# A change to a kernel

A Trainium2 kernel in Tile for eight cores. Each change is traced through the code before it is run; then its result is given, and at the end why.

## The inputs

From the reference program:

~~~python
D_MODEL = 1024
BATCH = 1
SEQ = 1024
DEPTH = 2
CTX_LEN = 256
GRID_W = 64
BLOCK = 128
WINDOW = 128
ROPE_BASE = 10000.0
EPS = 1e-6
NEG_INF = -1e30
H_A = 8
HKV_A = 2
G_A = H_A // HKV_A
HD_A = 64
SCALE_A = HD_A ** -0.5
H_B = 8
Q_LORA = 384
KV_LORA = 256
NOPE_B = 64
ROPE_B = 32
V_B = 64
SCALE_B = (NOPE_B + ROPE_B) ** -0.5
W_C = 512
CONV_K = 3
W_BRANCH = 512
IN_SIZES = (H_A * HD_A, HKV_A * HD_A, HKV_A * HD_A, W_BRANCH,
            Q_LORA, KV_LORA, ROPE_B, W_BRANCH,
            W_C, W_C, W_C, W_BRANCH,
            D_MODEL, D_MODEL, D_MODEL)
D_IN = sum(IN_SIZES)
kernel_name = "hybrid_gated_branch_diffusion_trunk"
_drawn_inputs = setup_float32
def setup_float32(seed: int = 0) -> dict:
    key = jax.random.key(0)
    ks = jax.random.split(key, 17)
    f32 = jnp.float32
    def nrm(k, shape, scale):
        return jax.random.normal(k, shape, f32) * scale
    return {
        "x": nrm(ks[0], (BATCH, SEQ, D_MODEL), 1.0),
        "c": nrm(ks[1], (BATCH, D_MODEL), 1.0),
        "ctx": nrm(ks[2], (BATCH, CTX_LEN, D_MODEL), 1.0),
        "c_ctx": nrm(ks[3], (D_MODEL,), 1.0),
        "w_mod": nrm(ks[4], (DEPTH, D_MODEL, 3 * D_MODEL), 0.5 * D_MODEL ** -0.5),
        "b_mod": nrm(ks[5], (DEPTH, 3 * D_MODEL), 0.01),
        "g_pre": 1.0 + nrm(ks[6], (DEPTH, D_MODEL), 0.05),
        "g_post": 1.0 + nrm(ks[7], (DEPTH, D_MODEL), 0.05),
        "w_in": nrm(ks[8], (DEPTH, D_MODEL, D_IN), D_MODEL ** -0.5),
        "sink": nrm(ks[9], (DEPTH, H_A), 1.0),
        "g_qa": 1.0 + nrm(ks[10], (DEPTH, Q_LORA), 0.05),
        "w_qb": nrm(ks[11], (DEPTH, Q_LORA, H_B * (NOPE_B + ROPE_B)), Q_LORA ** -0.5),
        "g_kva": 1.0 + nrm(ks[12], (DEPTH, KV_LORA), 0.05),
        "w_kvb": nrm(ks[13], (DEPTH, KV_LORA, H_B * (NOPE_B + V_B)), KV_LORA ** -0.5),
        "conv_w": nrm(ks[14], (DEPTH, CONV_K, W_C), CONV_K ** -0.5),
        "w_branch": nrm(ks[15], (DEPTH, 3, W_BRANCH, D_MODEL), W_BRANCH ** -0.5),
        "w_o": nrm(ks[16], (DEPTH, D_MODEL, D_MODEL), D_MODEL ** -0.5),
    }
def setup_float32(seed=0):
    import zlib
    import numpy as np
    out = dict(_drawn_inputs(seed))
    spreads = {}
    factors = {'b_mod': 3.01, 'g_post': 2.71, 'sink': 8.0, 'g_qa': 8.0, 'g_kva': 8.0}
    for name, (base, spread) in spreads.items():
        noise = np.random.default_rng([zlib.crc32(name.encode()), seed]).standard_normal(out[name].shape)
        drawn = base * np.exp(spread * noise) if base else spread * noise
        out[name] = jnp.asarray(drawn.astype(out[name].dtype))
    for name, factor in factors.items():
        out[name] = (out[name] * factor).astype(out[name].dtype)
    return out
def setup_inputs():
    return {k: jnp.asarray(v).astype(jnp.bfloat16) for k, v in setup_float32(0).items()}
~~~

## The kernel

This version passes the check below. Parts that the changes do not touch are left out, as marked.

~~~python
import numpy as np
import ml_dtypes
import concourse.bass as bass
from concourse import mybir
from concourse.kernels.custom_comms.mesh import tile_mesh_allgather_device, tile_mesh_alltoall_device
F16 = mybir.dt.float16
BF = mybir.dt.bfloat16
F32 = mybir.dt.float32
ALU = mybir.AluOpType
ACTF = mybir.ActivationFunctionType
AX = mybir.AxisListType.X
GROUPS = [list(range(8))]
EPS = 1e-6
TK = 160
NW = 8
O_LK = 0
O_QL = 320
O_KR = 800
O_KA = 960
O_VA = 1120
O_VAC = 1248
O_H = 1280
FR = 1312
# ... lines 24 to 40 left out
    tab = np.zeros((8, 128, 416), np.float32)
# ... lines 42 to 49 left out
        S = np.concatenate([np.tile(sb[:, t], (2, 1)), np.zeros((32, 32))], 1)
# ... lines 51 to 61 left out
    for hh in range(2):
# ... lines 63 to 79 left out
def kernel(tc, ins, outs):
    nc = tc.nc
    V, A, P, T = nc.vector, nc.scalar, nc.gpsimd, nc.tensor
# ... lines 83 to 101 left out
    with es:
        cp = es.enter_context(tc.tile_pool(name="const", bufs=1))
        wp = es.enter_context(tc.tile_pool(name="wring", bufs=NW))
        ap = es.enter_context(tc.tile_pool(name="act", bufs=1))
        sp = es.enter_context(tc.tile_pool(name="scr", bufs=2))
        pmm = es.enter_context(tc.tile_pool(name="pmm", bufs=2, space=bass.MemoryType.PSUM))
        pS = es.enter_context(tc.tile_pool(name="pS", bufs=4, space=bass.MemoryType.PSUM))
        pT = es.enter_context(tc.tile_pool(name="pT", bufs=1, space=bass.MemoryType.PSUM))
        pY = es.enter_context(tc.tile_pool(name="pY", bufs=1, space=bass.MemoryType.PSUM))
        es.enter_context(tc.manual_schedule())
        def mmt():
            return pmm.tile([128, 512], F32, name="mm", tag="mm")
        def smt():
            return pS.tile([128, 512], F32, name="S", tag="S")
# ... lines 116 to 153 left out
        def wload(l, c0, n=512, gate=None):
# ... lines 155 to 183 left out
        def wload_rest(l, W, gate_at, gate):
# ... lines 185 to 194 left out
            def wbload(i):
                t = wp.tile([128, 4, 1024], BF, name="w", tag="w")
                src = ins["w_branch"][l, i].rearrange("(k p) c -> p k c", p=128)
# ... lines 198 to 202 left out
            src = ins["w_o"][l].rearrange("(k p) c -> p k c", p=128)
# ... lines 204 to 208 left out
        tab = cp.tile([128, 416], F32, name="tab")
        nc.sync.dma_start(out=tab[:], in_=tab_d[bass.ds(pid_sp, 1), :, :].rearrange("o p f -> (o p) f"))
        Er = cp.tile([64, 128], F32, name="Er")
        nc.sync.dma_start(out=Er[:], in_=E_d[:, :])
        perm = cp.tile([128, 128], F16, name="perm")
# ... lines 214 to 221 stand in the diff
        V.memset(ones32[:], 1.0)
        every = ap.tile([128, 10, FR], F16, name="every")
        pt = pT.tile([128, 512], BF, name="pt", tag="T")
        T.transpose(pt[:, 0:16], crow[:], idbf[0:16, 0:16])
        cT = pt[:, 0:16]
# ... lines 227 to 232 left out
        V.tensor_copy(out=sc4[:, 0:2, :], in_=sc[:].rearrange("p (c k) -> p c k", c=2))
        V.tensor_tensor(sc4[:, 2:4, :], sc[:].rearrange("p (c k) -> p c k", c=2), sc4[:, 0:2, :], ALU.subtract)
        mymod = sp.tile([4, 2, 384], F32, name="mymod", tag="u", bufs=1)
        allmod = [ap.tile([96, 128], F32, name="allmod%d" % i) for i in range(2)]
        state = {}
        def mod_part(l):
            ps = mmt()
# ... lines 240 to 245 stand in the diff
            def __init__(self, out, src, stream, **pat):
                self.out, self.src, self.pat = out, src, pat
                self.cm = tc.collective(replica_groups=GROUPS, shared_outs=[out], sems=1, stream=stream)
                self.cc = self.cm.__enter__()
            def send(self):
                (recv,) = self.cc.sems
                inc = self.cc.remote_dma_broadcast_einops(self.out, self.src, remote_sem=recv, **self.pat)
                self.cc.wait_inc(recv, inc, acquire=[self.out])
                self.cm.__exit__(None, None, None)
# ... lines 255 to 257 left out
        xT = ap.tile([128, 8, TK], F32, name="xT")
        for (src, n, off) in ((xin, 128, 0), (cin, 32, 128)):
            pt = pT.tile([128, 8, n], BF, name="pt", tag="T")
# ... lines 261 to 263 left out
        pt = pT.tile([128, 512], BF, name="pt", tag="T")
# ... lines 265 to 267 left out
        V.tensor_copy(out=vec[:], in_=pt[:, 0:90])
        cw = cp.tile([128, 2, 3, 4], F32, name="cw")
        V.tensor_copy(out=cw[:].rearrange("p a b c -> p (a b c)"), in_=pt[:, 128:152])
# ... lines 271 to 275 left out
        gkva = vec[:, 86:90]
        modc = cp.tile([128, 2, 24, 2], F32, name="modc")
        av = cp.tile([128, 2, 8, 2], F32, name="av")
        gg = cp.tile([128, 2, 8, 2], F32, name="gg")
        def mod_cols(l):
            ps = mmt()
            T.matmul(ps[:, 0:48], lhsT=allmod[l][:], rhs=sel[:], start=True, stop=True)
            V.tensor_tensor(modc[:, l, :, :], ps[:, 0:48].rearrange("p (g c) -> p g c", c=2),
                            bmod[:, l, :].unsqueeze(2).broadcast_to([128, 24, 2]), ALU.add)
            V.scalar_tensor_tensor(av[:, l], modc[:, l, 8:16, :], 1.0,
                                   gpre[:, l, :].unsqueeze(2).broadcast_to([128, 8, 2]), ALU.add, ALU.mult)
            V.tensor_tensor(gg[:, l], modc[:, l, 16:24, :],
                            gpost[:, l, :].unsqueeze(2).broadcast_to([128, 8, 2]), ALU.mult)
# ... lines 289 to 295 stand in the diff
                T.matmul(st[:, 0:n], lhsT=ones[:], rhs=sq[:, k, 0:n], start=(k == 0), stop=(k == nk - 1))
# ... lines 297 to 305 stand in the diff
        def parts(a, b):
            r = []
            if a < 128:
                r.append((0, a, min(b, 128)))
            if b > 128:
                r.append((1, max(a, 128), b))
# ... lines 312 to 321 stand in the diff
                        if c == 0 and k % 2 == 1:
                            A.activation(o, x_, ACTF.Identity, bias=modc[:, l, k, c:c + 1], scale=av[:, l, k, c:c + 1])
                        else:
                            V.tensor_scalar(o, x_, av[:, l, k, c:c + 1], modc[:, l, k, c:c + 1], ALU.mult, ALU.add)
        def lat_mm(l, W, h, mine, a, b, N):
# ... lines 327 to 330 left out
            for k in range(8):
# ... lines 332 to 335 left out
                T.matmul(psA[0:64, 2 * n:3 * n], lhsT=W["kr"][:, k, :], rhs=h[:, k, a:b], start=False, stop=sp_,
                         skip_group_check=True)
# ... lines 338 to 341 left out
        def lat_norm(l, mine, st):
# ... lines 343 to 345 left out
            R = sp.tile([64, TK], F32, name="R", tag="R")
# ... lines 347 to 376 left out
        def akv_c(l, W, h, mine):
            ps = mmt()
            wkv = W["kv"]
            for k in range(8):
                T.matmul(ps[:, 0:32], lhsT=wkv[:, k, 256:384], rhs=h[:, k, 128:160], start=(k == 0), stop=(k == 7))
            for k in range(8):
                T.matmul(ps[:, 32:64], lhsT=wkv[:, k, 384:512], rhs=h[:, k, 128:160], start=(k == 0), stop=(k == 7))
            A.copy(mine[:, O_KA + 128:O_KA + 160], ps[:, 0:32])
            A.copy(mine[:, O_VAC:O_VAC + 32], ps[:, 32:64])
            mh = mine[:, O_H:O_H + 32].rearrange("p (k c) -> p k c", c=4)
            P.tensor_copy(out=mh[:, :, 2:4], in_=h[:, :, 128:160:31])
# ... lines 388 to 393 left out
        units = []
        debt = [0.0]
        def fill(us):
            debt[0] += us
            while units and debt[0] > 0.3 * units[0][0]:
                c, f = units.pop(0)
                f()
                debt[0] -= c
        def fill_all():
            fill(1e9)
            debt[0] = 0.0
        h = ap.tile([128, 8, TK], F16, name="h", tag="h")
        mine = ap.tile([128, FR], F16, name="mine", tag="mine")
        P.memset(mine[0:64, O_KR:O_KR + TK], 0.0)
        rs = h_stats(0, TK)
# ... lines 409 to 413 left out
        lat_cc = Gather(every[:, 1:9, :], mine[:], "lat", repeat="R p f -> S p R f")
# ... lines 415 to 428 left out
        nsink = cp.tile([128, 16], F32, name="nsink")
        msk = cp.tile([128, 256], BF, name="msk")
        nc.sync.dma_start(out=msk[:], in_=msk_d[bass.ds(pid_sp, 1), :, :].rearrange("o p f -> (o p) f"))
        id32 = cp.tile([128, 128], F32, name="id32")
        dma(id32[:], id32_d[:, :])
        wload_rest(0, W0, "zc", state["mine0"])
        W1 = wload_lat(1)
# ... lines 436 to 441 stand in the diff
            pe = N / 1950.0
            rx = every[:, 1:9, :]
            if l == 0:
                V.tensor_scalar(nsink[:], sinkb[:], -1.0, None, ALU.mult)
            def proj_units(wts, n, rhs, evac, per, cost=None):
                us = []
                box = {}
                for i, (wt, c) in enumerate(wts):
                    def f(i=i, wt=wt, c=c):
                        o = i % per
                        if o == 0:
                            box["ps"] = mmt()
                        ps = box["ps"]
                        for k in range(8):
                            T.matmul(ps[:, o * n:(o + 1) * n], lhsT=wt[:, k, c:c + 128], rhs=rhs[:, k, 0:n],
                                     start=(k == 0), stop=(k == 7))
                        if o == per - 1 or i == len(wts) - 1:
                            evac(i - o, o + 1, ps[:, 0:(o + 1) * n].rearrange("p (i t) -> p i t", i=o + 1))
# ... lines 460 to 472 left out
            def at(shape, name, dt=F16, tag=None):
                return ap.tile(shape, dt, name=name, tag=tag or name)
# ... lines 475 to 488 left out
            szA, szB, szC = at([128, 4, TK], "szA"), at([128, 4, TK], "szB"), at([128, 4, TK], "szC")
            zu = silu_units(W["zb"], szB)
            units.extend(zu[:2])
            units.append((0.2, qa_rot))
            units.extend(zu[2:])
            units.extend(silu_units(W["za"], szA))
            units.extend(silu_units(W["zc"], szC))
            bz = at([128, 4, TK], "bz")
# ... lines 497 to 503 stand in the diff
            latc = at([128, 2, 8, 32], "latc")
            kx = at([128, 8, 128], "kx")
            kc = at([128, 8, 32], "kc")
            P.tensor_copy(out=kc[64:128], in_=rx[64:128, :, O_KR + 128:O_KR + 160])
            P.tensor_copy(out=latc[:], in_=rx[:, :, O_LK:O_LK + 2 * TK].rearrange("p r (k t) -> p k r t", k=2)[:, :, :, 128:160])
# ... lines 509 to 514 left out
            def kproj(r0, rn):
# ... lines 516 to 519 left out
                pv = ps[0:64, 0:rn * TK].rearrange("p (r t) -> p r t", r=rn)
                A.copy(kx[0:64, r0:r0 + rn, :], pv[:, :, 0:128])
                V.tensor_copy(out=kc[0:64, r0:r0 + rn, :], in_=pv[:, :, 128:160])
            def qproj(r0, rn):
# ... lines 524 to 527 left out
                pv = ps[:, 0:rn * N].rearrange("p (r t) -> p r t", r=rn)
# ... lines 529 to 587 left out
            ccs = at([128, 4, 164], "ccs")
# ... lines 589 to 594 left out
            yzA, yzB, yzC = at([128, 4, TK], "yzA"), at([128, 4, TK], "yzB"), at([128, 4, TK], "yzC")
            def conv(i):
                def f():
                    cv = sp.tile([128, 164], F32, name="cv", tag="cv")
                    c1 = cv[:, 1:NC - 1]
                    V.tensor_scalar(c1, zz[:, i, 0:NC - 2], cw[:, l, 0, i:i + 1], None, ALU.mult)
                    for t in (1, 2):
                        V.scalar_tensor_tensor(c1, zz[:, i, t:NC - 2 + t], cw[:, l, t, i:i + 1], c1, ALU.mult, ALU.add)
                    P.tensor_tensor(yzC[:, i, 0:128], cv[:, 1:129], bz[:, i, 0:128], ALU.mult)
# ... lines 604 to 619 stand in the diff
                        if o == 0:
# ... lines 621 to 646 stand in the diff
            lpA = at([128, 8, 2], "lpA", F32)
# ... lines 648 to 659 stand in the diff
                        S = smt()
                        if t >= 8:
                            T.matmul(S[:, 0:256], lhsT=qcf[:, (t - 8) * 128:(t - 7) * 128], rhs=kcf, start=True, stop=True)
                            return S[:, 0:256]
                        q = qxf[:, t * 128:(t + 1) * 128]
                        if c < 2:
                            T.matmul(S[:], lhsT=q, rhs=kxf[:, c * 512:(c + 1) * 512], start=True, stop=True)
                            return S[:]
                        T.matmul(S[:, 0:256], lhsT=q, rhs=kcf, start=True, stop=True)
                        return S[:, 0:256]
                    return f
                kts = list(range(10)) if t < 8 else [8, 9]
                def pv(y, prT):
# ... lines 673 to 677 left out
            def b_finish(t0, n):
                lB = sp.tile([128, 10], F32, name="lB", tag="lB")
                V.tensor_reduce(lB[:, 0:n], lpB[:, t0:t0 + n, :], axis=AX, op=ALU.add)
                rl = sp.tile([128, 10], F32, name="rl", tag="rl")
                V.reciprocal(rl[:, 0:n], lB[:, 0:n])
                y16 = sp.tile([128, 10, 64], F16, name="y16", tag="yA16", bufs=1)
                V.tensor_tensor(y16[:, 0:n, :], y32B[:, t0:t0 + n, :], rl[:, 0:n].unsqueeze(2).broadcast_to([128, n, 64]), ALU.mult)
                pt = pT.tile([64, 8, 128], F16, name="pt", tag="T")
# ... lines 686 to 695 stand in the diff
                    T.transpose(pt[:, kt, :], vcT[:, kt * 4:(kt + 1) * 4, :].rearrange("p r t -> p (r t)"), id16[:])
                V.tensor_copy(out=vctx[:], in_=pt[:])
            def a_job(hh):
                kv, j, b = hh // 4, hh // 2, (hh % 2) * 64
                def c0():
                    S = smt()
# ... lines 702 to 706 left out
                def c1():
                    S = smt()
                    T.matmul(S[:, 0:256], lhsT=qAr[b:b + 64, j, :], rhs=kd[b:b + 64, kv, 384:640], start=True, stop=True)
                    return S[:, 0:256]
                def pv(y, prT):
                    for kt in range(5):
                        vv = vwin[:, kt, kv * 64:(kv + 1) * 64] if kt < 3 else vctx[:, kt - 3, kv * 64:(kv + 1) * 64]
                        T.matmul(y, lhsT=prT[:, kt * 128:(kt + 1) * 128], rhs=vv, start=(kt == 0), stop=(kt == 4))
# ... lines 715 to 736 stand in the diff
                def c0():
                    S = smt()
                    for i in range(4):
                        hh = half * 4 + i
                        b = (hh % 2) * 64
# ... lines 742 to 744 left out
                def pv(y, prT):
# ... lines 746 to 758 left out
                    def done():
                        pz = pY.tile([128, 64], F32, name="y", tag="Y")
                        for i in range(4):
                            b = (i % 2) * 64
                            T.matmul(pz[b:b + 64, (i // 2) * 32:(i // 2) * 32 + 32], lhsT=yc16[:], rhs=id16[:, i * 32:(i + 1) * 32],
                                     start=True, stop=True, tile_position=(0, b))
                        V.tensor_tensor(yzA[:, half * 2:half * 2 + 2, 128:160], pz[:].rearrange("p (i t) -> p i t", i=2),
                                        szA[:, half * 2:half * 2 + 2, 128:160], ALU.mult)
# ... lines 767 to 784 stand in the diff
                    job["m"] = nmc[:, 0:1]
                    return
                m = job.get("nm")
                if m is None:
                    m = sp.tile([128, 1], F32, name="nmt", tag="nmt", bufs=4)[:]
# ... lines 790 to 802 left out
            def job_T(job, t0, n, eng):
                pt = pT.tile([128, 640], F16, name="pt", tag="T")
# ... lines 805 to 813 left out
            def issue(job, n):
# ... lines 815 to 818 left out
                while n > 0 and job["todo"]:
                    S = job["todo"].pop(0)()
# ... lines 821 to 827 left out
            def step(old, mid, nxt, nn):
# ... lines 829 to 835 left out
                y = pY.tile([128, 64], F32, name="y", tag="Y") if old is not None else None
                parts_ = range(0, mid["nT"], 5) if mid is not None else [0]
                for t0 in parts_:
                    if mid is not None:
                        job_T(mid, t0, min(5, mid["nT"] - t0), mid["eng"][t0 // 5])
# ... lines 841 to 856 stand in the diff
                    job["after"] = []
# ... lines 858 to 880 stand in the diff
                    ps = mmt()
                    for i in range(4):
                        for k in range(4):
                            T.matmul(ps[:, i * n:(i + 1) * n], lhsT=W["br"][0][:, k, (c0 + i) * 128:(c0 + i + 1) * 128],
                                     rhs=yzA[:, k, a:b], start=(k == 0), stop=(k == 3))
                    pv = ps[:, 0:4 * n].rearrange("p (i t) -> p i t", i=4)
                    tmp = sp.tile([128, 4, 128], F32, name="mb", tag="mb")
                    tv = tmp[:, :, 0:n]
                    V.scalar_tensor_tensor(tv, tga[:, c0:c0 + 4, a:b], 1.0, pv, ALU.add, ALU.mult)
                    V.tensor_tensor(m16[:, c0:c0 + 4, a:b], macc[:, c0:c0 + 4, a:b], tv, ALU.add)
            if last:
# ... lines 892 to 905 left out
                A.activation(rf[:], s1[:], ACTF.Abs_reciprocal_sqrt, bias=epsb[float(16 * EPS)], scale=1.0 / 1024)
                for c in range(2):
                    sl = slice(c * 512, (c + 1) * 512)
                    t = sp.tile([128, 512], F32, name="tf", tag="u", bufs=1)
                    V.scalar_tensor_tensor(t[:], po[c][:], rf[:], ggrow[:, sl], ALU.mult, ALU.mult)
# ... lines 911 to 924 stand in the diff
                    for i in range(4):
                        for k in range(8):
                            T.matmul(ps[:, i * n:(i + 1) * n], lhsT=W["o"][c0 // 4][:, k, i * 128:(i + 1) * 128],
                                     rhs=m16[:, k, a:b], start=(k == 0), stop=(k == 7))
                    A.activation(sq[:, c0:c0 + 4, 0:n], ps[:, 0:4 * n].rearrange("p (i t) -> p i t", i=4), ACTF.Square)
                    for i in range(4):
                        def f(i=i, c0=c0, ps=ps):
                            A.activation(og[c0 // 4][:, i, 0:n], ps[:, i * n:(i + 1) * n], ACTF.Copy,
                                         scale=gg[:, l, c0 + i, (a >= 128) * 1:(a >= 128) * 1 + 1])
# ... lines 934 to 938 left out
            def out_stats(a, b, sq):
                return rms_stats(sq, 8, o1024, 16 * EPS, b - a)
            def out_res(a, b, og, rs):
                n = b - a
                for c0 in (0, 4):
# ... lines 944 to 973 stand in the diff
            wload_rest(1, W1, "ga", state["mine1"])
            def xtok_unit(k0):
                def f():
                    ps = mmt()
                    for k in range(4):
# ... lines 979 to 994 stand in the diff
        allo = every[:].rearrange("p r f -> p (r f)")[:, 0:8192].bitcast(BF).rearrange("p (r f) -> p r f", r=8)
        tile_mesh_allgather_device(tc, allo, fin[:], "R p f -> S p R f", replica_groups=GROUPS)
        nc.sync.dma_start(out=outs[0][0].rearrange("(r p) d -> p r d", p=128), in_=allo)
~~~

## The check

Each version is built for the chip and then run in the instruction-level simulator with its race detector on. The run must end, and the outputs must be finite and agree with the reference within bounds. A version can fail by a data race, a semaphore race, a deadlock, NaN or inf, wrong values, a read of memory that it has not written, or a refusal by the build. The simulator fills memory that was never written with NaN and refuses most reads of bytes that still belong to an earlier tile. Tile gives a tile its slot at its first write; tiles of one tag take their slots in the order in which the code first writes them, while other ready work may be reordered; a deadlock over slots is found when the kernel is built.

## Change 1, to the kernel above

~~~diff
--- before.py
+++ after.py
@@ -214,8 +214,6 @@
         nc.sync.dma_start(out=perm[:], in_=perm_d[:, :])
         o1024 = cp.tile([128, 128], BF, name="o1024")
         V.memset(o1024[:], 1.0 / 1024)
-        wz = cp.tile([128, 512], BF, name="wz")
-        V.memset(wz[:], 1.0)
         o256 = cp.tile([128, 128], BF, name="o256")
         V.memset(o256[:], 1.0 / 256)
         ones32 = cp.tile([128, 128], F32, name="ones32")
@@ -240,6 +238,7 @@
             for k in range(8):
                 T.matmul(ps[0:4, 0:384], lhsT=sc4[:, :, k], rhs=wm[l][:, k, 0:384], start=(k == 0), stop=(k == 7))
             state["mod"] = V.tensor_copy(out=mymod[:, l, :], in_=ps[0:4, 0:384]).ins.name
+            state["mod%d" % l] = state["mod"]
             tile_mesh_allgather_device(tc, allmod[l][:], mymod[:, l, :], "R c (j p) -> S (R c j) p", sizes={"j": 3},
                                        replica_groups=GROUPS, stream="mod%d" % l)
         class Gather:
@@ -289,7 +288,7 @@
         def warm(n):
             ps = mmt()
             for _ in range(n):
-                T.matmul(ps[:], lhsT=o1024[:], rhs=wz[:], start=True, stop=True)
+                T.matmul(ps[:], lhsT=o1024[:], rhs=o1024[:, 0:1].broadcast_to([128, 512]), start=True, stop=True)
         def rms_stats(sq, nk, ones, eps, n):
             st = mmt()
             for k in range(nk):
@@ -297,9 +296,23 @@
             rs = sp.tile([128, TK], F32, name="rs", tag="rs")
             A.activation(rs[:, 0:n], st[:, 0:n], ACTF.Abs_reciprocal_sqrt, bias=epsb[float(eps)])
             return rs
+        I32 = mybir.dt.int32
+        def dve_rsqrt(src, eps, n):
+            v = sp.tile([128, 32], F32, name="rv", tag="rv")
+            y = sp.tile([128, 32], F32, name="ry", tag="ry")
+            w = sp.tile([128, 32], F32, name="rw", tag="rw")
+            vv, yy, ww = v[:, 0:n], y[:, 0:n], w[:, 0:n]
+            V.tensor_scalar(vv, src, float(eps), None, ALU.add)
+            V.tensor_scalar(ww.bitcast(I32), vv.bitcast(I32), 1, None, ALU.logical_shift_right)
+            V.tensor_scalar(yy.bitcast(I32), ww.bitcast(I32), -1, 0x5f3759df, ALU.mult, ALU.add)
+            for _ in range(3):
+                V.scalar_tensor_tensor(ww, yy, -0.5, yy, ALU.mult, ALU.mult)
+                V.tensor_tensor(ww, ww, vv, ALU.mult)
+                V.scalar_tensor_tensor(yy, ww, 1.5, yy, ALU.add, ALU.mult)
+            return y
         def h_stats(a, b):
             n = b - a
-            sq = sp.tile([128, 8, TK], BF, name="sq", tag="sq")
+            sq = sp.tile([128, 8, n], BF, name="sq", tag="sq" if n <= 64 else "mt")
             for k in (0, 4):
                 A.activation(sq[:, k:k + 4, 0:n], xT[:, k:k + 4, a:b], ACTF.Square)
             return rms_stats(sq, 8, o1024, EPS, n)
@@ -312,10 +325,11 @@
             return r
         def h_gen(l, h, a, b, rs):
             n = b - a
-            for k0 in range(0, 8, 2):
-                u = sp.tile([128, 2, TK], F32, name="xh", tag="mb")
-                V.tensor_tensor(u[:, :, 0:n], xT[:, k0:k0 + 2, a:b], rs[:, 0:n].unsqueeze(1).broadcast_to([128, 2, n]), ALU.mult)
-                for i in range(2):
+            g = 2 if n > 64 else 4
+            for k0 in range(0, 8, g):
+                u = sp.tile([128, g, TK if g == 2 else 64], F32, name="xh", tag="mb")
+                V.tensor_tensor(u[:, :, 0:n], xT[:, k0:k0 + g, a:b], rs[:, 0:n].unsqueeze(1).broadcast_to([128, g, n]), ALU.mult)
+                for i in range(g):
                     k = k0 + i
                     for c, aa, bb in parts(a, b):
                         o, x_ = h[:, k, aa:bb], u[:, i, aa - a:bb - a]
@@ -436,6 +450,7 @@
         wload_small(1, W1)
         xtok = ap.tile([128, 1024], F32, name="xtok")
         ggrow = ap.tile([128, 1024], F32, name="ggrow")
+        ggT = ap.tile([8, 128], F32, name="ggT")
         def layer(l, W, h, mine, Wn):
             last = l == 1
             N = 128 if last else TK
@@ -497,7 +512,11 @@
             def bz_evac(i0, g, pv):
                 V.tensor_tensor(bz[:, i0:i0 + g, 0:N], pv, szC[:, i0:i0 + g, 0:N], ALU.mult)
             units.extend(proj_units([(W["bc"], i * 128) for i in range(4)], N, h, bz_evac, G))
-            fill(12 * 8 * pe)
+            if last:
+                units[12:12] = state["late0"]
+                fill(14 * 8 * pe + 2.0)
+            else:
+                fill(12 * 8 * pe)
             debt[0] = 0.0
             tga, tgb, tgc = at([128, 8, TK], "tga"), at([128, 8, TK], "tgb"), at([128, 8, TK], "tgc")
             units.extend(gate_units(W["ga"], tga))
@@ -604,16 +623,18 @@
                     if not last:
                         P.tensor_tensor(yzC[:, i, 128:160], cv[:, 131:163], bz[:, i, 128:160], ALU.mult)
                 return f
+            if not last:
+                units.append((1.6, lambda: mod_part(1)))
             gcu = gate_units(W["gc"], tgc)
             for i in range(4):
                 units.extend(gcu[2 * i:2 * i + 2])
                 units.append((0.0, conv(i)))
             units.extend(gate_units(W["gb"], tgb))
             macc = sp.tile([128, 8, TK], F32, name="macc", tag="u", bufs=1)
-            def merge_units(bi, yz, tg, first):
+            def merge_units(bi, yz, tg, first, n):
                 us = []
                 box = {}
-                per = 2 if not last else 4
+                per = 2 if n > 128 else 4
                 for dt in range(8):
                     def f(dt=dt):
                         o = dt % per
@@ -621,26 +642,127 @@
                             box["ps"] = mmt()
                         ps = box["ps"]
                         for k in range(4):
-                            T.matmul(ps[:, o * N:(o + 1) * N], lhsT=W["br"][bi][:, k, dt * 128:(dt + 1) * 128],
-                                     rhs=yz[:, k, 0:N], start=(k == 0), stop=(k == 3))
+                            T.matmul(ps[:, o * n:(o + 1) * n], lhsT=W["br"][bi][:, k, dt * 128:(dt + 1) * 128],
+                                     rhs=yz[:, k, 0:n], start=(k == 0), stop=(k == 3))
                         if o == per - 1:
                             c0 = dt - o
-                            pv = ps[:, 0:per * N].rearrange("p (i t) -> p i t", i=per)
-                            ma = macc[:, c0:c0 + per, 0:N]
+                            pv = ps[:, 0:per * n].rearrange("p (i t) -> p i t", i=per)
+                            ma = macc[:, c0:c0 + per, 0:n]
                             if first:
-                                V.scalar_tensor_tensor(ma, tg[:, c0:c0 + per, 0:N], 1.0, pv, ALU.add, ALU.mult)
+                                V.scalar_tensor_tensor(ma, tg[:, c0:c0 + per, 0:n], 1.0, pv, ALU.add, ALU.mult)
                             else:
                                 tmp = sp.tile([128, 4, 128], F32, name="mb", tag="mb")
-                                tv = tmp[:].rearrange("p a b -> p (a b)")[:, 0:per * N].rearrange("p (i t) -> p i t", i=per)
-                                V.scalar_tensor_tensor(tv, tg[:, c0:c0 + per, 0:N], 1.0, pv, ALU.add, ALU.mult)
+                                tv = tmp[:].rearrange("p a b -> p (a b)")[:, 0:per * n].rearrange("p (i t) -> p i t", i=per)
+                                V.scalar_tensor_tensor(tv, tg[:, c0:c0 + per, 0:n], 1.0, pv, ALU.add, ALU.mult)
                                 P.tensor_tensor(ma, ma, tv, ALU.add)
-                    us.append((4 * pe, f))
+                    us.append((4 * n / 1950.0, f))
                 return us
             if last:
                 units.extend(state["late"])
-            else:
-                units.append((1.6, lambda: mod_part(1)))
-            units.extend(merge_units(2, yzC, tgc, True))
+            units.extend(merge_units(2, yzC, tgc, True, N))
+            if not last:
+                mn = ap.tile([128, FR], F16, name="mine", tag="mine")
+                state["mn"] = mn
+                cx = {}
+                def bc(v):
+                    return v.unsqueeze(2).broadcast_to([128, 8, 32])
+                def c_tmp():
+                    t = sp.tile([128, 8, 32], F32, name="cx", tag="cx")
+                    return t[:]
+                def c_init():
+                    P.memset(mn[0:64, O_KR:O_KR + TK], 0.0)
+                    P.memset(mn[:, O_QL:O_QL + 3 * TK].rearrange("p (i t) -> p i t", i=3)[:, :, 128:160], 0.0)
+                    P.memset(mn[:, O_H:O_H + 32], 0.0)
+                    mod_cols(1)
+                    yo = sp.tile([128, 4, 32], F16, name="yo", tag="yo", bufs=1)
+                    V.tensor_tensor(yzB[0:64, :, 128:160], yRc[:, 0::2, :], szB[0:64, :, 128:160], ALU.mult)
+                    V.tensor_copy(out=yo[64:128], in_=yRc[:, 1::2, :])
+                    V.tensor_tensor(yzB[64:128, :, 128:160], yo[64:128], szB[64:128, :, 128:160], ALU.mult)
+                def c_merge(bi, yz, tg):
+                    def f():
+                        ps = mmt()
+                        for dt in range(8):
+                            for k in range(4):
+                                T.matmul(ps[:, dt * 32:(dt + 1) * 32], lhsT=W["br"][bi][:, k, dt * 128:(dt + 1) * 128],
+                                         rhs=yz[:, k, 128:160], start=(k == 0), stop=(k == 3))
+                        t = c_tmp()
+                        V.scalar_tensor_tensor(t, tg[:, :, 128:160], 1.0, ps[:, 0:256].rearrange("p (i t) -> p i t", i=8),
+                                               ALU.add, ALU.mult)
+                        if bi == 1:
+                            V.tensor_tensor(macc[:, :, 128:160], macc[:, :, 128:160], t, ALU.add)
+                        else:
+                            cx["m"] = sp.tile([128, 8, 32], F16, name="m16c", tag="m16c", bufs=1)
+                            V.tensor_tensor(cx["m"][:], macc[:, :, 128:160], t, ALU.add)
+                    return f
+                def c_out(half):
+                    def f():
+                        if half == 0:
+                            cx["ps"] = mmt()
+                        ps = cx["ps"]
+                        for i in range(half * 4, half * 4 + 4):
+                            for k in range(8):
+                                T.matmul(ps[:, i * 32:(i + 1) * 32], lhsT=W["o"][half][:, k, (i % 4) * 128:(i % 4 + 1) * 128],
+                                         rhs=cx["m"][:, k, :], start=(k == 0), stop=(k == 7))
+                        if half == 1:
+                            pv = ps[:, 0:256].rearrange("p (i t) -> p i t", i=8)
+                            cx["sq"] = sp.tile([128, 8, 32], BF, name="sqc", tag="sqc")
+                            A.activation(cx["sq"][:], pv, ACTF.Square)
+                            cx["og"] = c_tmp()
+                            V.tensor_tensor(cx["og"], pv, bc(gg[:, 0, :, 1]), ALU.mult)
+                    return f
+                def c_stat(ones, nk):
+                    ps = mmt()
+                    for k in range(nk):
+                        T.matmul(ps[:, 0:32], lhsT=ones[:], rhs=cx["sq"][:, k, :], start=(k == 0), stop=(k == nk - 1))
+                    return ps[:, 0:32]
+                def c_res():
+                    rs = dve_rsqrt(c_stat(o1024, 8), 16 * EPS, 32)
+                    V.tensor_tensor(cx["og"], cx["og"], rs[:].unsqueeze(1).broadcast_to([128, 8, 32]), ALU.mult)
+                    V.tensor_tensor(xT[:, :, 128:160], xT[:, :, 128:160], cx["og"], ALU.add)
+                    cx["sq"] = sp.tile([128, 8, 32], BF, name="sqc", tag="sqc")
+                    A.activation(cx["sq"][:], xT[:, :, 128:160], ACTF.Square)
+                def c_h():
+                    rs = dve_rsqrt(c_stat(o1024, 8), EPS, 32)
+                    t = c_tmp()
+                    V.tensor_tensor(t, xT[:, :, 128:160], rs[:].unsqueeze(1).broadcast_to([128, 8, 32]), ALU.mult)
+                    V.tensor_tensor(t, t, bc(av[:, 1, :, 1]), ALU.mult)
+                    cx["h"] = sp.tile([128, 8, 32], F16, name="hnc", tag="m16c", bufs=1)
+                    V.tensor_tensor(cx["h"][:], t, bc(modc[:, 1, 0:8, 1]), ALU.add)
+                def c_lat():
+                    hh, wkv = cx["h"], Wn["kv"]
+                    ps = mmt()
+                    cx["ps"] = ps
+                    for k in range(8):
+                        for i in range(2):
+                            T.matmul(ps[:, i * 32:(i + 1) * 32], lhsT=wkv[:, k, i * 128:(i + 1) * 128], rhs=hh[:, k, :],
+                                     start=(k == 0 and i == 0), stop=(k == 7), skip_group_check=True)
+                        T.matmul(ps[0:64, 128:160], lhsT=Wn["kr"][:, k, :], rhs=hh[:, k, :], start=False, stop=(k == 7),
+                                 skip_group_check=True)
+                        T.matmul(ps[:, 64:96], lhsT=wkv[:, k, 256:384], rhs=hh[:, k, :], start=False, stop=(k == 7),
+                                 skip_group_check=True)
+                        T.matmul(ps[:, 96:128], lhsT=wkv[:, k, 384:512], rhs=hh[:, k, :], start=False, stop=(k == 7),
+                                 skip_group_check=True)
+                    cx["sq"] = sp.tile([128, 8, 32], BF, name="sqc", tag="sqc")
+                    A.activation(cx["sq"][:, 0:2, :], ps[:, 0:64].rearrange("p (i t) -> p i t", i=2), ACTF.Square)
+                    lc32 = c_tmp()
+                    cx["l"] = lc32
+                    V.tensor_copy(out=lc32[:, 0:4, :], in_=ps[:, 0:128].rearrange("p (i t) -> p i t", i=4))
+                    V.tensor_copy(out=lc32[0:64, 4, :], in_=ps[0:64, 128:160])
+                    P.tensor_copy(out=mn[:, O_KA + 128:O_KA + 160], in_=lc32[:, 2, :])
+                    P.tensor_copy(out=mn[:, O_VAC:O_VAC + 32], in_=lc32[:, 3, :])
+                def c_norm():
+                    lc32 = cx["l"]
+                    rs = dve_rsqrt(c_stat(o256, 2), EPS, 32)
+                    for i in range(2):
+                        V.scalar_tensor_tensor(mn[:, O_LK + i * TK + 128:O_LK + i * TK + 160], lc32[:, i, :],
+                                               gkva[:, 2 + i:3 + i], rs[:], ALU.mult, ALU.mult)
+                    R = sp.tile([64, TK], F32, name="R", tag="R")
+                    V.tensor_tensor(R[:, 0:32], lc32[0:64, 4, :], tab[0:64, 384:416], ALU.mult)
+                    ps = mmt()
+                    T.matmul(ps[:, 0:32], lhsT=Er[:], rhs=R[:, 0:32], start=True, stop=True)
+                    A.copy(mn[64:128, O_KR + 128:O_KR + 160], ps[64:128, 0:32])
+                units.extend([(0.3, c_init), (0.9, c_merge(1, yzB, tgb)), (0.9, c_merge(0, yzA, tga)), (0.8, c_out(0)),
+                          (0.8, c_out(1)), (0.6, c_res), (0.6, c_h), (1.0, c_lat), (0.6, c_norm)])
             nqt = 8 if last else 10
             lpB = at([128, 10, 3], "lpB", F32)
             V.memset(lpB[:], 0.0)
@@ -648,12 +770,13 @@
             nmA = at([128, 8], "nmA", F32)
             y32B = sp.tile([128, 10, 64], F32, name="y32B", tag="mt")
             y32A = sp.tile([128, 8, 64], F32, name="y32A", tag="mt")
-            ysend = at([64, 8, TK], "ysend")
-            yR = at([64, 8, TK], "yR")
+            ysend = at([64, 8, 128], "ysend")
+            yR = at([64, 8, 128], "yR")
+            ysc, yRc = at([64, 8, 32], "ysc"), at([64, 8, 32], "yRc")
             vctx = at([128, 2, 128], "vctx")
             jobs = []
             deferred = []
-            y_cc = Gather(yR[:, :, 0:N], ysend[:, :, 0:N], "y", rearrange="R p S t -> S p R t")
+            yc_cc = None if last else Gather(yRc[:], ysc[:], "yc", rearrange="R p S t -> S p R t")
             def b_job(t):
                 def mk(c):
                     def f():
@@ -686,10 +809,18 @@
                 for i in range(n):
                     T.transpose(pt[:, i, :], y16[:, i, :], id16[:])
                 if t0 == 8:
-                    V.tensor_copy(out=ysend[:, :, 128:160], in_=pt[:, 0:2, :].rearrange("p c (r t) -> p (c r) t", r=4))
+                    V.tensor_copy(out=ysc[:], in_=pt[:, 0:2, :].rearrange("p c (r t) -> p (c r) t", r=4))
+                    yc_cc.send()
                 else:
-                    V.tensor_copy(out=ysend[:, :, 0:128], in_=pt[:])
-                    y_cc.send()
+                    V.tensor_copy(out=ysend[:], in_=pt[:])
+                    state["y"].send()
+                    if not last:
+                        state["cc"] = Gather(every[:, 1:9, :], mn[:], "lat", repeat="R p f -> S p R f")
+            def open_y():
+                while not last and "mod1" not in state:
+                    c, f = units.pop(0)
+                    f()
+                state["y"] = Gather(yR[:], ysend[:], "y", rearrange="R p S t -> S p R t")
             def vctx_make():
                 pt = pT.tile([128, 2, 128], F16, name="pt", tag="T")
                 for kt in range(2):
@@ -715,22 +846,26 @@
                     A.copy(y32A[:, hh, :], y)
                 return dict(chunks=[c0, c1], third=nsink[:, 8 * l + hh:8 * l + hh + 1], nm=nmA[:, hh:hh + 1], lp=lpA[:, hh, :],
                             nT=5, pv=pv, eng=(0,))
-            def a_finish(between):
+            def a_finish(h0, n, between=None):
+                hs = slice(h0, h0 + n)
                 es_ = sp.tile([128, 8], F32, name="es", tag="es")
-                V.tensor_tensor(es_[:], nmA[:], nsink[:, 8 * l:8 * l + 8], ALU.subtract)
-                A.activation(es_[:], es_[:], ACTF.Exp)
+                e = es_[:, 0:n]
+                V.tensor_tensor(e, nmA[:, hs], nsink[:, 8 * l + h0:8 * l + h0 + n], ALU.subtract)
+                A.activation(e, e, ACTF.Exp)
                 lA = sp.tile([128, 8], F32, name="lA", tag="lA")
-                V.tensor_reduce(lA[:], lpA[:], axis=AX, op=ALU.add)
-                V.tensor_tensor(lA[:], lA[:], es_[:], ALU.add)
+                V.tensor_reduce(lA[:, 0:n], lpA[:, hs, :], axis=AX, op=ALU.add)
+                V.tensor_tensor(e, lA[:, 0:n], e, ALU.add)
                 rA = sp.tile([128, 8], F32, name="rA", tag="rA")
-                V.reciprocal(rA[:], lA[:])
+                V.reciprocal(rA[:, 0:n], e)
                 yA16 = sp.tile([128, 8, 64], F16, name="yA16", tag="yA16", bufs=1)
-                V.tensor_tensor(yA16[:], y32A[:], rA[:].unsqueeze(2).broadcast_to([128, 8, 64]), ALU.mult)
-                between()
+                V.tensor_tensor(yA16[:, 0:n, :], y32A[:, hs, :], rA[:, 0:n].unsqueeze(2).broadcast_to([128, n, 64]), ALU.mult)
+                if between is not None:
+                    between()
                 pt = pT.tile([128, 512], F16, name="pt", tag="T")
-                for i in range(4):
+                for i in range(n // 2):
                     T.transpose(pt[:, i * 128:(i + 1) * 128], yA16[:, 2 * i:2 * i + 2, :].rearrange("p a d -> p (a d)"), id16[:])
-                V.tensor_tensor(yzA[:, :, 0:128], pt[:].rearrange("p (i t) -> p i t", i=4), szA[:, :, 0:128], ALU.mult)
+                V.tensor_tensor(yzA[:, h0 // 2:(h0 + n) // 2, 0:128], pt[:, 0:64 * n].rearrange("p (i t) -> p i t", i=n // 2),
+                                szA[:, h0 // 2:(h0 + n) // 2, 0:128], ALU.mult)
             def ac_job(half):
                 lc = sp.tile([128, 1], F32, name="lc", tag="lc")
                 nm = sp.tile([128, 1], F32, name="nmx", tag="nmx")
@@ -767,18 +902,25 @@
                     deferred.append(done)
                 return dict(chunks=[c0], third=skc[:, half:half + 1], nm=nm[:], lp=lc[:], nT=2, pv=pv, eng=(0,), defers=True)
             fp = 8 * pe
+            def yzb_make():
+                yRo = at([128, 4, 128], "yRo", tag="ccs")
+                V.tensor_tensor(yzB[0:64, :, 0:128], yR[:, 0::2, :], szB[0:64, :, 0:128], ALU.mult)
+                V.tensor_copy(out=yRo[64:128], in_=yR[:, 1::2, :])
+                V.tensor_tensor(yzB[64:128, :, 0:128], yRo[64:128], szB[64:128, :, 0:128], ALU.mult)
+                future[0] = 0.0
+                units.extend(merge_units(1, yzB, tgb, False, 128))
+            future = [32 * 128 / 1950.0]
             if not last:
                 skc = at([128, 2], "skc", F32)
                 for i in range(4):
                     for half in range(2):
                         V.tensor_copy(out=skc[i * 32:(i + 1) * 32, half:half + 1],
                                       in_=nsink[i * 32:(i + 1) * 32, half * 4 + i:half * 4 + i + 1])
-                jobs += [b_job(8), b_job(9), lambda: b_finish(8, 2)]
-            jobs += [b_job(0), b_job(1), vctx_make, a_job(0), b_job(2), a_job(1), b_job(3), a_job(2), b_job(4), a_job(3),
-                     b_job(5), a_job(4), b_job(6), b_job(7), lambda: b_finish(0, 8)]
-            if not last:
-                jobs += [ac_job(0), ac_job(1)]
-            jobs += [a_job(5), a_job(6), a_job(7)]
+                jobs += [b_job(8), b_job(9), lambda: b_finish(8, 2), b_job(0), vctx_make, ac_job(0), b_job(1), ac_job(1), a_job(0)]
+            else:
+                jobs += [b_job(0), b_job(1), vctx_make, a_job(0)]
+            jobs += [b_job(2), a_job(1), b_job(3), a_job(2), b_job(4), a_job(3), b_job(5), lambda: a_finish(0, 4), open_y,
+                     b_job(6), b_job(7), lambda: b_finish(0, 8), a_job(4), a_job(5), a_job(6), yzb_make, a_job(7)]
             def job_nm(job):
                 nmc, n = job["nmc"], len(job["S"])
                 if n == 1 and job["third"] is None:
@@ -841,16 +983,16 @@
                     if t0 == 0:
                         if ahead:
                             maxima(nn, ahead)
-                        fill(share)
+                        fill_pt()
                 if mid is not None and mid["nT"] > 5:
-                    fill(share)
+                    fill_pt()
                 if old is not None:
                     old["pv"](y[:], old["prT"])
                     todo, deferred[:] = deferred[:-1] if old.get("defers") else deferred[:], \
                         deferred[-1:] if old.get("defers") else []
                     for f in todo + old["after"]:
                         f()
-                fill(share)
+                fill_pt()
             seq = []
             for job in jobs:
                 if isinstance(job, dict):
@@ -858,23 +1000,17 @@
                     seq.append(job)
                 else:
                     seq[-1]["after"].append(job)
-            npts = sum((3 if j["nT"] == 10 else 2) for j in seq)
-            share = sum(c for c, _ in units) / npts
+            pts = [sum((3 if j["nT"] == 10 else 2) for j in seq)]
+            def fill_pt():
+                fill((sum(c for c, _ in units) - debt[0] + future[0]) / max(pts[0], 1))
+                pts[0] -= 1
             old = mid = None
             for i, job in enumerate(seq + [None, None]):
                 step(old, mid, job, seq[i + 1] if i + 1 < len(seq) else None)
                 old, mid = mid, job
-            fill_all()
-            yRo = at([128, 4, TK], "yRo", tag="ccs")
-            V.tensor_tensor(yzB[0:64, :, 0:N], yR[:, 0::2, 0:N], szB[0:64, :, 0:N], ALU.mult)
-            V.tensor_copy(out=yRo[64:128, :, 0:N], in_=yR[:, 1::2, 0:N])
-            V.tensor_tensor(yzB[64:128, :, 0:N], yRo[64:128, :, 0:N], szB[64:128, :, 0:N], ALU.mult)
-            units.extend(merge_units(1, yzB, tgb, False))
-            a_finish(lambda: fill_all())
-            if not last:
-                mod_cols(1)
+            a_finish(4, 4, fill_all)
             A.activation(junk0[:], ept[:, 0:1], ACTF.Abs_reciprocal_sqrt)
-            m16 = at([128, 8, TK], "m16", tag="ysend")
+            m16 = at([128, 8, 128], "m16", tag="ysend")
             def merge(a, b):
                 n = b - a
                 for c0 in (0, 4):
@@ -911,14 +1047,11 @@
                     V.tensor_tensor(fin[:, sl], t[:], xtok[:, sl], ALU.add)
                 return fin
             hn = ap.tile([128, 8, TK], F16, name="h", tag="h")
-            mn = ap.tile([128, FR], F16, name="mine", tag="mine")
-            lat_cc = Gather(every[:, 1:9, :], mn[:], "lat", repeat="R p f -> S p R f")
-            P.memset(mn[0:64, O_KR:O_KR + TK], 0.0)
-            P.memset(mn[:, O_QL:O_QL + 3 * TK].rearrange("p (i t) -> p i t", i=3)[:, :, 128:160], 0.0)
+            mn, lat_cc = state["mn"], state["cc"]
             def out_mm(a, b):
                 n = b - a
                 og = [sp.tile([128, 4, 128], F32, name="og", tag="pr") for _ in range(2)]
-                sq = sp.tile([128, 8, TK], BF, name="sq", tag="sq")
+                sq = sp.tile([128, 8, 64], BF, name="sq", tag="sq")
                 late = []
                 for c0 in (0, 4):
                     ps = smt()
@@ -944,30 +1077,29 @@
                     o = og[c0 // 4][:, :, 0:n]
                     V.tensor_tensor(o, o, rs[:, 0:n].unsqueeze(1).broadcast_to([128, 4, n]), ALU.mult)
                     V.tensor_tensor(xT[:, c0:c0 + 4, a:b], xT[:, c0:c0 + 4, a:b], o, ALU.add)
-            R0, R1 = (0, 128), (128, 160)
-            merge(*R0)
-            og0, sq0, late0 = out_mm(*R0)
-            merge(*R1)
-            rs0 = out_stats(*R0, sq0)
+            H0, H1 = (0, 64), (64, 128)
+            merge(*H0)
+            merge(*H1)
+            og0, sq0, late0 = out_mm(*H0)
+            rs0 = out_stats(*H0, sq0)
+            og1, sq1, late1 = out_mm(*H1)
             for f in late0:
                 f()
-            out_res(*R0, og0, rs0)
-            og1, sq1, late1 = out_mm(*R1)
+            out_res(*H0, og0, rs0)
+            rs1 = out_stats(*H1, sq1)
             for f in late1:
                 f()
-            rs1 = out_stats(*R1, sq1)
-            warm(3)
-            rh0 = h_stats(*R0)
-            warm(4)
-            h_gen(1, hn, *R0, rh0)
-            out_res(*R1, og1, rs1)
-            st0 = lat_mm(1, Wn, hn, mn, *R0, 128)
-            rh1 = h_stats(*R1)
-            h_gen(1, hn, *R1, rh1)
+            warm(2)
+            rh0 = h_stats(*H0)
+            out_res(*H1, og1, rs1)
+            warm(2)
+            h_gen(1, hn, *H0, rh0)
+            rh1 = h_stats(*H1)
+            st0 = lat_mm(1, Wn, hn, mn, *H0, 128)
+            h_gen(1, hn, *H1, rh1)
+            lat_norm(1, mn, st0)
+            st1 = lat_mm(1, Wn, hn, mn, *H1, 128)
             kA, t2 = akv_x(1, Wn, hn, mn)
-            lat_norm(1, mn, st0)
-            st1 = lat_mm(1, Wn, hn, mn, *R1, 128)
-            akv_c(1, Wn, hn, mn)
             lat_norm(1, mn, st1)
             state["mine1"] = akv_rot(kA, t2, mn)
             lat_cc.send()
@@ -979,16 +1111,22 @@
                         T.transpose(ps[:, k * 128:(k + 1) * 128], xT[:, k0 + k, 0:128], id32[:])
                     A.copy(xtok[:, k0 * 128:(k0 + 4) * 128], ps[:])
                 return f
-            def gg_unit(k0):
-                def f():
+            def ggt_unit():
+                ps = mmt()
+                T.transpose(ps[0:8, 0:128], gg[:, 1, :, 0], id32[:])
+                A.copy(ggT[:], ps[0:8, 0:128])
+                P.tensor_tensor(ggrow[0:8, :].rearrange("p (k t) -> p k t", k=8), ggT[:].unsqueeze(1).broadcast_to([8, 8, 128]),
+                                id32[0:8, 0:8].unsqueeze(2).broadcast_to([8, 8, 128]), ALU.mult)
+            def ggrow_unit():
+                pss = []
+                for c in range(2):
                     ps = mmt()
-                    for k in range(4):
-                        dg = sp.tile([128, 128], F32, name="dg", tag="cv")
-                        P.tensor_scalar(dg[:], id32[:], gg[:, 1, k0 + k, 0:1], None, ALU.mult)
-                        T.matmul(ps[:, k * 128:(k + 1) * 128], lhsT=ones32[:], rhs=dg[:], start=True, stop=True)
-                    A.copy(ggrow[:, k0 * 128:(k0 + 4) * 128], ps[:])
-                return f
-            state["late"] = [(1.0, xtok_unit(0)), (1.0, xtok_unit(4)), (1.2, gg_unit(0)), (1.2, gg_unit(4))]
+                    T.matmul(ps[:], lhsT=ones32[0:8, :], rhs=ggrow[0:8, c * 512:(c + 1) * 512], start=True, stop=True)
+                    pss.append(ps)
+                for c in range(2):
+                    A.copy(ggrow[:, c * 512:(c + 1) * 512], pss[c][:])
+            state["late0"] = [(0.2, ggt_unit), (1.0, xtok_unit(0)), (1.0, xtok_unit(4))]
+            state["late"] = [(2.2, ggrow_unit)]
             return hn, mn
         h, mine = layer(0, W0, h, mine, W1)
         fin = layer(1, W1, h, mine, None)
~~~

### Trace

1. The diff, in order.
- `wz` goes; `warm` streams `o1024[:, 0:1]` broadcast to 512.
- `mod_part` also sets `state["mod0"]`/`state["mod1"]`.
- `dve_rsqrt`: tags `rv`, `ry`, `rw`. `h_stats`: tag `sq` or `mt`. `h_gen`: groups of 2 or 4 in `mb`.
- `ggT` is new; layer 1 inserts `late0` at `units[12:12]`, with a larger fill.
- `mod_part(1)` moves earlier; `merge_units` takes `n`.
- Context units `c_init`..`c_norm`: tags `cx`, `yo`, `m16c`, `sqc`; tile `mn` moves up.
- `ysend`/`yR` shrink; `ysc`/`yRc` and stream "yc" are new; "y" and "lat" open elsewhere.
- `a_finish` is halved; `yzb_make`, `fill_pt` and the job order change.
- The tail runs halves H0, H1; `gg_unit` becomes `ggt_unit` plus `ggrow_unit`.

2. `warm`: moving operand [128,512] with step 0, output one 2 KiB bank. `o1024` is memset before it. The result is never read. Closed.

3. `dve_rsqrt`. Is the bit trick damaged by fp32 arithmetic? `ww` is v>>1 as int32, about 5e8, above 2^24. The Trainium skill says integer operands are exact only below 2^24, so `ALU.mult, ALU.add` rounds by tens of units. That moves the seed by about 1e-5 relative, against a seed error of some 3 percent. Three Newton steps w = -0.5·y·y·v, y = (w+1.5)·y take that below fp32 noise. `src` is the one PSUM input. The shift writes `ww` before the multiply reads it. Values hold.

4. `h_stats`. n=160: [128,8,160] bf16, 2560 bytes, equal to `y32B`'s 10·64·4 in `mt`. n=64: [128,8,64] under `sq`, the shape of `out_mm`'s `sq`. `h_gen` at n=64: `u` is [128,4,64], k0 = 0, 4, k reaches 7. Fits.

5. `late0` at index 12. Costs in layer 1: pe = 0.0656, 8·pe = 0.525. If each projection list has four units, index 12 is inside a group of four that holds one `mm` slot. Can the two `mm` slots lock? `ggt_unit` takes one slot and `A.copy` frees it; each `xtok_unit` then does the same. Tile gives slots from the free ones at first write, so the free slot serves all three in turn while the held bank is untouched. The budget 14·0.525+2.0 = 9.35 ends inside a group of four, so a bank is also held across the following setup. Users that need one `mm` tile at a time go through the other slot. `ggrow_unit` needs two tiles, but runs after complete groups of gates. The setup's use of `mmt` is left out. No lock is shown.

6. `ggT`: the transpose gives [8,128]. `ggrow[r, k, t] = ggT[r,t]·id32[r,k]`; `ones32[0:8,:]` sums over r, giving `ggT[k,t]` on every partition. Both matmuls precede the copies into `ggrow`. `gg[:,1]` comes from `mod_cols(1)` in `c_init`, in layer 0. GpSimd touches SBUF only. Right values.

7. `mod_part(1)` and `macc`. Both `mymod` and `macc` use tag `u` with one buffer. `mymod` is written in that unit, `macc` first in `merge_units(2)`, later in the list. `open_y` pops units until `"mod1"` is in `state`, and that unit sits before `gcu`, so the loop ends. Slot order holds.

8. `merge_units`: n=160: per 2, 320 columns; n=128: per 4, 512 columns, one bank; `tmp` has 512. `first` runs over all 160 columns for branch 2; branch 1 touches 0:128, and `c_merge(1)` touches 128:160. No double count.

9. Do context units read before their producers? `c_init` reads `yRc`, filled by `yc_cc.send()` in the after-list of job 2 of the sequence; `c_merge(0)` reads `yzA[:, :, 128:160]` from the `ac_job` callbacks, jobs 4 and 6 of 20. The units queue ahead of `c_init`, among others, roughly 15.7 µs of gates, 1.6 of mod and 2.6 of merge, against about 6.6 for the context part and 2.1 of `future`. Spread over the points, `c_init` falls around three quarters through. `open_y` can pull only up to `mod_part`. Producers come first.

10. `cx` has two slots: t, t, `og`, c_h's t, `lc32`. `og` takes slot 0 after the first t, is last used in `c_res`; `lc32` takes it in `c_lat`. `m16c` has one: `m` is last read in `c_out(1)`, `hnc` written in `c_h`. `sqc` alternates, each read by `c_stat` before the third.

11. `c_lat` in one bank: only k=0, i=0 has `start=True`. The Trainium skill says such a matmul clears the written bits of its whole bank over the quadrants written, 128 partitions here. The other four first writes find clear bits and overwrite, then add. Columns 0:32, 32:64, 64:96, 96:128, 128:160 are disjoint.

12. Is every byte of `mn` sent written? KR rows 0:64 by memset, rows 64:128 context by `c_norm`; LK context by `c_norm`; QL context by memset; KA context and VAC by `c_lat`; H memset over 32 columns. The x parts come from `lat_norm`, `akv_x`, `akv_rot` as before. `hn[:, :, 128:160]` stays unwritten; layer 1 uses N = 128 and the removed `akv_c` call was the printed reader of those columns. Closed on the printed lines.

13. "lat" opens inside `b_finish(0, 8)`, while `a_job(4..7)` remain. Could a peer overwrite `every` under a read? Those jobs read `qAr`, `kd`, `vwin`, `vctx`; `vctx_make` runs near the start. `kx`, `kc`, `latc` are copies. How `vwin` and `kd` are made is left out; nothing printed reads `every` later in layer 0.

14. `yzb_make` writes `yRo` into tag `ccs` before the old `fill_all`. Conv units stand ahead of gb, merge and context units, so they are traced by then. `future` reserves 2.1 µs for the merge units. `m16` reuses `ysend` after "y" is complete.

15. `a_finish(0, 4)` runs after b_job(5), two jobs past a_job(3). Columns 0:4 of `nmA`, `lpA`, `y32A` are set; `yzA[:, 0:2]` then `[:, 2:4]`. Four heads give two transposes, 256 columns. Good.

16. Tail: `out_mm` for H0 and H1 take 2+2 of four `S` slots. `rs`: rs0, rs1, rh0 after `out_res(H0)`, rh1 after `out_res(H1)`; `sq` likewise. The `og` writes are partly in left-out lines 934-938; `out_res` frees c0=0 first.

17. Weights: `c_out` reads `W["o"]` and `c_lat` reads `Wn["kv"]` while branch 0 and 1 weights stay live: br0, br1, two of o, kv and ql make six of eight slots. The full load order is left out.

18. Space: added `cx` 2048, `yo` 256, `m16c` 512, `sqc` 1024, `rv`/`ry`/`rw` 768, `ggT` 512, `ysc`+`yRc` 1024; removed `wz` 1024, `sq` 3072, `ysend`+`yR` 1024. Growth is about 1 KiB.

19. Weighing: no fault follows from the printed lines. The riskiest new access is the remote write into `every` after "lat" opens early; it is closed by the list of operands of the remaining jobs, which are copies as far as printed. Second is the weight ring under the early `c_lat`. The forecast is a pass.

Verdict before the run: it passes the check (chance of passing: 69 in 100).

### Result

The version passed the check.

## Why change 1 passed

A near version read memory that it had not written, or went out of bounds:

~~~text
concourse.bass_interp.WorkerFailure: Worker process crashed during simulation: 1 (exit code 1), 3 (exit code 1), 4 (exit code 1), 5 (exit code 1), 6 (exit code 1), 7 (exit code 1), 8 (exit code 1)
Worker 1 raised RuntimeError: Attempt to read data for psum tensor mm_2121 (id: 153) accessed memory that's potentially conflicting with
- mm_1887 (line 113, id: 143)
~~~

From that version to this one:

~~~diff
--- before.py
+++ after.py
@@ -737,9 +737,9 @@
                             T.matmul(ps[:, i * 32:(i + 1) * 32], lhsT=wkv[:, k, i * 128:(i + 1) * 128], rhs=hh[:, k, :],
                                      start=(k == 0 and i == 0), stop=(k == 7), skip_group_check=True)
-                        T.matmul(ps[0:64, 64:96], lhsT=Wn["kr"][:, k, :], rhs=hh[:, k, :], start=False, stop=(k == 7),
+                        T.matmul(ps[0:64, 128:160], lhsT=Wn["kr"][:, k, :], rhs=hh[:, k, :], start=False, stop=(k == 7),
                                  skip_group_check=True)
-                        T.matmul(ps[:, 96:128], lhsT=wkv[:, k, 256:384], rhs=hh[:, k, :], start=False, stop=(k == 7),
+                        T.matmul(ps[:, 64:96], lhsT=wkv[:, k, 256:384], rhs=hh[:, k, :], start=False, stop=(k == 7),
                                  skip_group_check=True)
-                        T.matmul(ps[:, 128:160], lhsT=wkv[:, k, 384:512], rhs=hh[:, k, :], start=False, stop=(k == 7),
+                        T.matmul(ps[:, 96:128], lhsT=wkv[:, k, 384:512], rhs=hh[:, k, :], start=False, stop=(k == 7),
                                  skip_group_check=True)
                     cx["sq"] = sp.tile([128, 8, 32], BF, name="sqc", tag="sqc")
@@ -747,7 +747,8 @@
                     lc32 = c_tmp()
                     cx["l"] = lc32
-                    V.tensor_copy(out=lc32[:, 0:5, :], in_=ps[:, 0:160].rearrange("p (i t) -> p i t", i=5))
-                    P.tensor_copy(out=mn[:, O_KA + 128:O_KA + 160], in_=lc32[:, 3, :])
-                    P.tensor_copy(out=mn[:, O_VAC:O_VAC + 32], in_=lc32[:, 4, :])
+                    V.tensor_copy(out=lc32[:, 0:4, :], in_=ps[:, 0:128].rearrange("p (i t) -> p i t", i=4))
+                    V.tensor_copy(out=lc32[0:64, 4, :], in_=ps[0:64, 128:160])
+                    P.tensor_copy(out=mn[:, O_KA + 128:O_KA + 160], in_=lc32[:, 2, :])
+                    P.tensor_copy(out=mn[:, O_VAC:O_VAC + 32], in_=lc32[:, 3, :])
                 def c_norm():
                     lc32 = cx["l"]
@@ -757,5 +758,5 @@
                                                gkva[:, 2 + i:3 + i], rs[:], ALU.mult, ALU.mult)
                     R = sp.tile([64, TK], F32, name="R", tag="R")
-                    V.tensor_tensor(R[:, 0:32], lc32[0:64, 2, :], tab[0:64, 384:416], ALU.mult)
+                    V.tensor_tensor(R[:, 0:32], lc32[0:64, 4, :], tab[0:64, 384:416], ALU.mult)
                     ps = mmt()
                     T.matmul(ps[:, 0:32], lhsT=Er[:], rhs=R[:, 0:32], start=True, stop=True)
~~~

The tightest place is `c_lat`, where five context products share one `mm` bank. The `kr` product has only 64 output partitions, so its 32 columns are half written. In the passing version it goes to `ps[0:64, 128:160]`, and the evacuation is split. `lc32[:, 0:4, :]` takes `ps[:, 0:128]`, whose columns were all written on 128 partitions, and `lc32[0:64, 4, :]` takes `ps[0:64, 128:160]`, exactly what `kr` wrote. `R` then reads only `lc32[0:64, 4, :]`.

The near version put `kr` in columns 64:96 of partitions 0:64 and copied `ps[:, 0:160]` on all 128 partitions. Partitions 64:128 of those columns had not been written in this tile and still belonged to the slot's earlier tile. The message fits: a read of `mm_2121` meets `mm_1887`. It does not name the instruction, but of the differing lines in the near version only this copy reads a PSUM tile, and with those lines changed the version passed.

The deciding rule comes from the check: most reads of bytes that still belong to an earlier tile are refused, this copy's among them. In the printed near lines the copied leftovers reach no consumer, since `R` reads only partitions 0:64; what a chip would do there is not run.

The trace in hindsight. Step 11 came nearest. It placed the five column ranges and the single start flag correctly, but never compared the partitions that `kr` writes with those that the copy reads, so the real risk went untested.

False: step 9, "about 6.6" for the context units; the printed costs sum to 6.5. Step 12, "the removed `akv_c` call was the printed reader"; the removed `lat_mm` over `R1` read those columns too. Step 15, "two jobs past a_job(3)"; `b_job(5)` directly follows it.

Step 5's four-unit lists and free-slot rule were assumed. Steps 13 and 17 rested on left-out lines. The pass settles, for the simulator, the doubts about `every`, the weight ring and the `mm` slots.

To carry over. When products of different partition counts are packed into one PSUM tile and evacuated together, compare the partitions written with those read, column range by column range, not only the columns.
